# A change to a kernel

A Trainium2 kernel in Tile for eight cores. Each change is traced through the code before it is run; then its result is given, and at the end why.

## The inputs

From the reference program:

~~~python
D_MODEL = 1024
BATCH = 1
SEQ = 1024
DEPTH = 1
EPS = 1e-6
SC_WIDTH = 1024
SC_CONV_WIDTH = 3
SSM_D_INNER = 1024
SSM_HEADDIM = 64
SSM_HEADS = SSM_D_INNER // SSM_HEADDIM
SSM_GROUPS = 4
SSM_HPG = SSM_HEADS // SSM_GROUPS
SSM_STATE = 128
SSM_CONV_WIDTH = 4
SSM_CHUNK = 128
SSM_CONV_DIM = SSM_D_INNER + 2 * SSM_GROUPS * SSM_STATE
GLA_HEADS = 4
GLA_KEY_DIM = D_MODEL // 2
GLA_VAL_DIM = D_MODEL
GLA_HEAD_K = GLA_KEY_DIM // GLA_HEADS
GLA_HEAD_V = GLA_VAL_DIM // GLA_HEADS
GLA_GATE_RANK = 16
GLA_GATE_NORMALIZER = 16.0
GLA_CHUNK = 64
N_BRANCHES = 3
D_FF = 4 * D_MODEL
SPLIT_SIZES = (
    SC_WIDTH, SC_WIDTH, SC_WIDTH,
    SSM_D_INNER, SSM_CONV_DIM, SSM_HEADS,
    GLA_KEY_DIM, GLA_KEY_DIM, GLA_VAL_DIM, GLA_VAL_DIM, GLA_GATE_RANK,
    N_BRANCHES * D_MODEL,
)
IN_WIDTH = 12320
kernel_name = "hybrid_conv_ssd_gla_block"
_drawn_inputs = setup_float32
def setup_float32(seed: int = 0) -> dict:
    key = jax.random.key(0)
    ks = jax.random.split(key, 24)
    f32 = jnp.float32
    def nrm(k, shape, scale):
        return jax.random.normal(k, shape, f32) * scale
    dt0 = jnp.exp(jax.random.uniform(ks[7], (DEPTH, SSM_HEADS), f32, math.log(1e-3), math.log(1e-1)))
    return {
        "x": nrm(ks[0], (BATCH, SEQ, D_MODEL), 1.0),
        "norm_mix_w": 1.0 + nrm(ks[1], (DEPTH, D_MODEL), 0.02),
        "w_in": nrm(ks[2], (DEPTH, D_MODEL, IN_WIDTH), D_MODEL ** -0.5),
        "conv_a_w": nrm(ks[3], (DEPTH, SC_CONV_WIDTH, SC_WIDTH), SC_CONV_WIDTH ** -0.5),
        "w_out_a": nrm(ks[4], (DEPTH, SC_WIDTH, D_MODEL), SC_WIDTH ** -0.5),
        "ssm_conv_w": nrm(ks[5], (DEPTH, SSM_CONV_WIDTH, SSM_CONV_DIM), SSM_CONV_WIDTH ** -0.5),
        "ssm_conv_b": nrm(ks[6], (DEPTH, SSM_CONV_DIM), 0.02),
        "ssm_dt_bias": dt0 + jnp.log(-jnp.expm1(-dt0)),
        "ssm_a_log": jnp.log(jax.random.uniform(ks[8], (DEPTH, SSM_HEADS), f32, 1.0, 16.0)),
        "ssm_d": 1.0 + nrm(ks[9], (DEPTH, SSM_HEADS), 0.1),
        "ssm_norm_w": 1.0 + nrm(ks[10], (DEPTH, SSM_D_INNER), 0.02),
        "w_out_ssm": nrm(ks[11], (DEPTH, SSM_D_INNER, D_MODEL), SSM_D_INNER ** -0.5),
        "gla_w_gk2": nrm(ks[12], (DEPTH, GLA_GATE_RANK, GLA_KEY_DIM), GLA_GATE_RANK ** -0.5),
        "gla_b_gk": nrm(ks[13], (DEPTH, GLA_KEY_DIM), 0.1),
        "gla_norm_w": 1.0 + nrm(ks[14], (DEPTH, GLA_HEAD_V), 0.02),
        "w_out_gla": nrm(ks[15], (DEPTH, GLA_VAL_DIM, D_MODEL), GLA_VAL_DIM ** -0.5),
        "w_o": nrm(ks[16], (DEPTH, D_MODEL, D_MODEL), D_MODEL ** -0.5),
        "norm_mlp_w": 1.0 + nrm(ks[17], (DEPTH, D_MODEL), 0.02),
        "w_mlp_up": nrm(ks[18], (DEPTH, D_MODEL, D_FF), D_MODEL ** -0.5),
        "w_mlp_down": nrm(ks[19], (DEPTH, D_FF, D_MODEL), D_FF ** -0.5),
        "norm_f_w": 1.0 + nrm(ks[20], (D_MODEL,), 0.02),
    }
def setup_float32(seed=0):
    import zlib
    import numpy as np
    out = dict(_drawn_inputs(seed))
    spreads = {}
    factors = {'ssm_conv_b': 4.13,
     'ssm_norm_w': 6.615,
     'gla_b_gk': 4.717,
     'gla_norm_w': 8.0,
     'norm_mlp_w': 3.618,
     'norm_f_w': 2.96}
    for name, (base, spread) in spreads.items():
        noise = np.random.default_rng([zlib.crc32(name.encode()), seed]).standard_normal(out[name].shape)
        drawn = base * np.exp(spread * noise) if base else spread * noise
        out[name] = __import__('jax').numpy.asarray(drawn.astype(out[name].dtype))
    for name, factor in factors.items():
        out[name] = (out[name] * factor).astype(out[name].dtype)
    return out
def setup_inputs():
    return {k: jnp.asarray(v).astype(jnp.bfloat16) for k, v in setup_float32(0).items()}
~~~

## The kernel

This version passes the check below. Parts that the changes do not touch are left out, as marked.

~~~python
from concourse import mybir
import concourse.bass as bass
from concourse.masks import make_identity
from concourse.replica_groups import CoreAddress, get_dma_mask_from_physical, logical_to_physical_core_id
F32, BF = mybir.dt.float32, mybir.dt.bfloat16
AF = mybir.ActivationFunctionType
ALU = mybir.AluOpType
PE = mybir.EngineType.PE
SP = mybir.EngineType.SP
PL = mybir.EngineType.Pool
ALL8 = [list(range(8))]
MC = ("core_a", "core_b", "hbm")
G4 = ("core_b", "hbm")
EPS = 1e-6
OFF_Z, OFF_XS, OFF_B, OFF_C, OFF_DT = 3072, 4096, 5120, 5632, 6144
OFF_Q, OFF_K, OFF_V, OFF_G, OFF_GK, OFF_GATE = 6160, 6672, 7184, 8208, 9232, 9248
def input_shard_spec():
    return {
        "conv_a_w": (None, None, MC),
        "ssm_dt_bias": (None, G4),
        "ssm_a_log": (None, G4),
        "ssm_d": (None, G4),
        "ssm_norm_w": (None, G4),
        "gla_w_gk2": (None, None, G4),
        "gla_b_gk": (None, G4),
    }
def kernel(tc, ins, outs):
    nc = tc.nc
    pid = nc.partition_id()
    w_in = ins["w_in"]
    mm = nc.tensor.matmul
    V, S, P = nc.vector, nc.scalar, nc.gpsimd
    def wcols(start, n):
        return w_in[0, :, bass.ds(start, n)].rearrange("(k p) c -> p k c", p=128)
    with (
        tc.manual_schedule(engines={PE, SP, PL}),
        tc.sbuf_pool(name="long", bufs=1) as L,
    ):
        slot = [L.tile([128, 8, 1024], BF, name="slot%d" % i) for i in range(7)]
        xs, wA = slot[4], slot[5][:, :, 0:384].rearrange("p k (b c) -> p k b c", c=128)
        for j in range(8):
            nc.sync.dma_start(out=xs[:, j, :], in_=ins["x"][0, 128 * j:128 * j + 128, :])
            if j in (1, 2, 3):
                nc.sync.dma_start(out=wA[:, :, j - 1, :], in_=wcols(1024 * (j - 1) + pid * 128, 128))
        vp = L.tile([19, 128], BF, name="vp")
        nc.scalar.dma_start(out=vp[0:8, :], in_=ins["norm_mix_w"][0, :].rearrange("(a b) -> a b", b=128))
        nc.scalar.dma_start(out=vp[8:16, :], in_=ins["norm_mlp_w"][0, :].rearrange("(a b) -> a b", b=128))
        nc.scalar.dma_start(out=vp[16:19, :], in_=ins["conv_a_w"][0, :, :])
        ident = L.tile([128, 128], BF, name="ident")
        make_identity(nc, ident[:])
        neghalf = L.tile([128, 1], F32, name="neghalf")
        P.memset(neghalf[:], -0.5)
        negone = L.tile([128, 1], F32, name="negone")
        P.memset(negone[:], -1.0)
        recvA = L.tile([128, 8, 128], BF, name="recvA")
        recvY = L.tile([128, 8, 2, 128], BF, name="recvY")
        sendY = L.tile([128, 8, 2, 128], BF, name="sendY")
        recvG = L.tile([128, 8, 5, 128], BF, name="recvG")
        VT = L.tile([128, 19], F32, name="VT")
        ob = sendY[:].rearrange("p a b c -> p (a b c)")[:, 0:1024]
        def rstd_of(pool, ms, eps, tag, e=-0.5):
            r = pool.tile([128, 1], F32, name="rs_" + tag)
            P.tensor_scalar(r[:], ms, eps, None, ALU.add)
            P.tensor_tensor(r[:], r[:], (neghalf if e == -0.5 else negone)[:], ALU.pow)
            return r
        def load_rows(t, src, behind=None):
            v = src.rearrange("(k p) c -> p k c", p=128)
            for i in range(2):
                d = nc.sync.dma_start(out=t[:, 4 * i:4 * i + 4, :], in_=v[:, 4 * i:4 * i + 4, :])
                if behind is not None:
                    tc.add_manual_dep(d.ins, behind.ins.name, mybir.DependencyInfo(mybir.DependencyClass.Sync, mybir.DependencyReason.DATA), reason="bulk load behind the exchange")
            return t
        def upw(i):
            return ins["w_mlp_up"][0, :, 1024 * i:1024 * i + 1024]
        def gate(b, c, n):
            if b == 0 and c < 4:
                return recvG[:, c:c + n, 0, :]
            p0 = 16 + 8 * b + c
            return recvG[:].rearrange("p a b c -> p (a b) c")[:, p0:p0 + n, :]
        def body(a, cc):
            with tc.sbuf_pool(name="h", bufs=1) as H:
                hT = H.tile([128, 8, 1024], BF, name="hT")
                body2(a, cc, hT)
        def body2(a, cc, hT):
            acc = hT[:, 0:2, :].rearrange("p a b -> p (a b)").bitcast(F32).rearrange("p (a b) -> p a b", b=128)
            sA, sY, sG = cc.sems
            g = nc.s_assert_within(pid - 4 * a, 0, 3, skip_runtime_bounds_check_because="inside the arm of this half of the cores")
            ng = (1, 5)[a]
            with tc.sbuf_pool(name="s1", bufs=1) as A:
                sendA = A.tile([128, 8, 128], BF, name="sendA")
                sendG = A.tile([128, 8, ng, 128], BF, name="sendG")
                T = lambda n, shape, d=BF: (n, A.tile(shape, d, name=n))
# ... lines 93 to 98 left out
                if a == 0:
                    C = dict(common + [
# ... lines 101 to 112 left out
                else:
                    C = dict(common + [
# ... lines 115 to 130 left out
                (ssm_loads, gla_loads)[a](nc, ins, g, wcols, C)
                woA = load_rows(slot[0], ins["w_out_a"][0])
                woB = load_rows(slot[1], ins["w_out_ssm"][0])
                woC = load_rows(slot[2], ins["w_out_gla"][0])
                wo = load_rows(slot[3], ins["w_o"][0])
                up2 = load_rows(slot[6], upw(2))
                with (
                    tc.sbuf_pool(name="s1w", bufs=2) as W,
                    tc.psum_pool(name="ps0", bufs=2) as Q0,
                ):
                    UA = W.tile([128, 1026], BF, name="UA", bufs=1)
                    diagA = W.tile([128, 3, 128], BF, name="diagA", bufs=1)
                    V.memset(UA[:, 0:2], 0.0)
                    pv = Q0.tile([128, 19], BF, name="pv", bufs=1)
                    nc.tensor.transpose(pv[:], vp[:], ident[0:19, 0:19])
                    V.tensor_copy(VT[:], pv[:])
                    for k in range(3):
                        V.tensor_scalar(diagA[:, k, :], ident[:], VT[:, 16 + k:17 + k], None, ALU.mult)
                    def stageT(j):
                        junk = W.tile([128, 1024], BF, name="junk")
                        ss = W.tile([128, 1], F32, name="ssx")
                        S.activation(junk[:], xs[:, j, :], AF.Square, scale=1.0 / 32, accum_out=ss[:])
                        r = rstd_of(W, ss[:], EPS, "x")
                        dr = W.tile([128, 128], BF, name="dr")
                        V.tensor_scalar(dr[:], ident[:], r[:], None, ALU.mult)
                        pt = Q0.tile([128, 8, 128], F32, name="pt")
                        for k in range(8):
                            mm(pt[:, k, :], lhsT=xs[:, j, 128 * k:128 * k + 128], rhs=dr[:], start=True, stop=True)
                        for q in range(2):
                            V.tensor_tensor(hT[:, 4 * q:4 * q + 4, 128 * j:128 * j + 128], pt[:, 4 * q:4 * q + 4, :], VT[:, 4 * q:4 * q + 4].unsqueeze(2).to_broadcast([128, 4, 128]), ALU.mult)
                    def stageA(j):
                        pa = Q0.tile([128, 3, 128], F32, name="pa")
                        for b in range(3):
                            for k in range(8):
                                mm(pa[:, b, :], lhsT=wA[:, k, b, :], rhs=hT[:, k, 128 * j:128 * j + 128], start=(k == 0), stop=(k == 7))
                        ax = W.tile([128, 2, 128], BF, name="ax")
                        S.copy(ax[:], pa[:, 0:2, :])
                        V.tensor_tensor(UA[:, 2 + 128 * j:130 + 128 * j], pa[:, 2, :], ax[:, 0, :], ALU.mult)
                        return ax
                    def stageA2(j, ax):
                        pu = Q0.tile([128, 128], F32, name="pu", bufs=1)
                        for k in range(3):
                            mm(pu[:], lhsT=diagA[:, k, :], rhs=UA[:, 128 * j + k:128 * j + k + 128], start=(k == 0), stop=(k == 2))
                        V.tensor_tensor(sendA[:, j, :], pu[:], ax[:, 1, :], ALU.mult)
                    stageT(0)
                    stageT(1)
                    early = (ssm_early, gla_early)[a](nc, C, hT, ident, Q0)
                    prev = None
                    for j in range(8):
                        cur = stageA(j)
                        if j in early:
                            early[j]()
                        if j + 2 < 8:
                            stageT(j + 2)
                        if prev is not None:
                            stageA2(j - 1, prev)
                        prev = cur
                    stageA2(7, prev)
                    early[8]()
                up = [load_rows(slot[4 + i], upw(i)) for i in range(2)]
                inc = cc.remote_dma_broadcast_einops(recvA[:], sendA[:], remote_sem=sA, rearrange="R p S f -> S p R f")
                cc.wait_inc(sA, inc, acquire=[recvA[:]])
                def t_out(pool, psum, yn, j, nw):
                    po = psum.tile([128, 2, 128], BF, name="pto", bufs=1)
                    for t in range(2):
                        nc.tensor.transpose(po[:, t, :], yn[:, 128 * t:128 * t + 128], ident[:])
                    for t in range(2):
                        S.activation(sendY[:, j, t, :], po[:, t, :], AF.Copy, scale=nw[:, t:t + 1])
                incs = []
                def send_g():
                    incs.append(cc.remote_dma_broadcast_einops(recvG[:, :, 0:ng, :], sendG[:], remote_sem=sG, rearrange="R p S t f -> S p R t f"))
                pyA = []
                def proj_a(m0, psum, n):
                    for c in range(m0, m0 + n):
                        if c % 4 == 0:
                            pyA.append(psum.tile([128, 4, 128], F32, name="pbig", bufs=2))
                        for k in range(8):
                            mm(pyA[-1][:, c % 4, :], lhsT=woA[:, k, 128 * c:128 * c + 128], rhs=recvA[:, k, :], start=(k == 0), stop=(k == 7))
                def finish(last):
                    inc = cc.remote_dma_broadcast_einops(recvY[:], sendY[:], remote_sem=sY, rearrange="R p S t f -> S p R t f")
                    cc.wait_inc(sY, inc, acquire=[recvY[:]])
                    cc.wait_inc(sG, incs[0], acquire=[recvG[:]])
                    for h in range(2):
                        e = V.scalar_tensor_tensor(acc[:, 4 * h:4 * h + 4, :], gate(0, 4 * h, 4), 1.0, pyA[h][:], ALU.add, ALU.mult)
                        tc.add_manual_dep(e.ins, last.ins.name, mybir.DependencyInfo(mybir.DependencyClass.NoSync, mybir.DependencyReason.DATA), reason="merge behind the last chunk")
                (ssm_arm, gla_arm)[a](tc, nc, g, C, hT, ident, sendY, sendG, rstd_of, t_out, proj_a, send_g, finish)
                sent = cc.last_trigger
            with (
                tc.sbuf_pool(name="row", bufs=1, reuse_waits="tile") as R,
            ):
                slotb = R.tile([128, 8, 1024], BF, name="slotb")
                xown = R.tile([128, 1024], BF, name="xown")
                dx = nc.sync.dma_start(out=xown[:], in_=ins["x"][0, bass.ds(pid * 128, 128), :])
                tc.add_manual_dep(dx.ins, sent.ins.name, mybir.DependencyInfo(mybir.DependencyClass.Sync, mybir.DependencyReason.DATA), reason="load behind the exchange")
                nfb = R.tile([128, 1024], BF, name="nfb")
                nc.sync.dma_start(out=nfb[:], in_=ins["norm_f_w"][:].unsqueeze(0).to_broadcast([128, 1024]))
                mT = R.tile([128, 8, 128], BF, name="mT")
                x1 = R.tile([128, 1024], F32, name="x1")
                with tc.psum_pool(name="psr", bufs=3, reuse_waits="tile") as QR, tc.sbuf_pool(name="roww", bufs=2, reuse_waits="tile") as RW:
                    up.append(up2)
                    up.append(load_rows(slot[0], upw(3), sent))
                    dnw = lambda i: ins["w_mlp_down"][0, 1024 * i:1024 * i + 1024, :]
                    dn = [load_rows(slotb, dnw(0), sent)]
                    for b, (w, rhs) in enumerate((
                        (woB, lambda k: recvY[:, k // 2, k % 2, :]),
                        (woC, lambda k: recvY[:, 4 + k // 2, k % 2, :]),
                    ), 1):
                        n = 4 // b
                        for h in range(2 * b):
                            py = QR.tile([128, n, 128], F32, name="py")
                            for m in range(n):
                                c = 128 * (n * h + m)
                                for k in range(8):
                                    mm(py[:, m, :], lhsT=w[:, k, c:c + 128], rhs=rhs(k), start=(k == 0), stop=(k == 7))
                            hs = slice(n * h, n * h + n)
                            tmp = RW.tile([128, n, 128], F32, name="tmp")
                            V.scalar_tensor_tensor(tmp[:], gate(b, n * h, n), 1.0, py[:], ALU.add, ALU.mult)
                            V.tensor_tensor((mT if b == 2 else acc)[:, hs, :], tmp[:], acc[:, hs, :], ALU.add)
                        dn.append(load_rows(slot[b], dnw(b), sent))
                    dn.append(load_rows(hT, dnw(3), sent))
                    def hpiece(n):
                        pt2 = QR.tile([128, 2, 128], BF, name="pt2", bufs=2)
                        for t in range(2):
                            c = 256 * n + 128 * t
                            nc.tensor.transpose(pt2[:, t, :], x1b[:, c:c + 128], ident[:])
                        V.tensor_tensor(h2T[:, 2 * n:2 * n + 2, :], pt2[:], VT[:, 8 + 2 * n:10 + 2 * n].unsqueeze(2).to_broadcast([128, 2, 128]), ALU.mult)
                    aT = R.tile([128, 32, 128], BF, name="aT")
                    ss2 = R.tile([128, 4], F32, name="ss2")
                    x1b = R.tile([128, 1024], BF, name="x1b")
                    h2T = R.tile([128, 8, 128], BF, name="h2T")
                    def wo_mm(px, n, ks):
                        for k in ks:
                            mm(px[:], lhsT=mT[:, k, :], rhs=wo[:, k, 256 * n:256 * n + 256], start=(k == 0), stop=(k == 7))
                    def wo_out(px, n):
                        ns = slice(256 * n, 256 * n + 256)
                        V.scalar_tensor_tensor(x1[:, ns], px[:], 0.5, xown[:, ns], ALU.mult, ALU.add)
                        S.copy(x1b[:, ns], x1[:, ns])
                    px = [QR.tile([128, 256], F32, name="px", bufs=2) for n in range(2)]
                    for ks in (range(0, 6), range(6, 8)):
                        for n in range(2):
                            wo_mm(px[n], n, ks)
                    wo_out(px[0], 0)
                    wo_out(px[1], 1)
                    for n in (2, 3):
                        p = QR.tile([128, 256], F32, name="px", bufs=2)
                        wo_mm(p, n, range(8))
                        wo_out(p, n)
                        if n == 2:
                            hpiece(0)
                            hpiece(1)
                    hpiece(2)
                    pu0 = QR.tile([128, 4, 128], F32, name="py")
                    def up0(ks):
                        for f in range(4):
                            for k in ks:
                                mm(pu0[:, f, :], lhsT=up[0][:, k, 128 * f:128 * f + 128], rhs=h2T[:, k, :], start=(k == 0 and f == 0), stop=(k == 7 and f == 3))
# ... lines 287 to 289 left out
                    rl = R.tile([128, 4, 128], BF, name="rl0")
                    S.activation(rl[:], pu0[:], AF.Relu)
                    V.tensor_tensor(aT[:, 0:4, :], rl[:], rl[:], ALU.mult)
                    for n in range(4):
                        ns = slice(256 * n, 256 * n + 256)
                        jk = RW.tile([128, 256], BF, name="jk", bufs=1)
                        S.activation(jk[:], x1[:, ns], AF.Square, scale=1.0 / 32, accum_out=ss2[:, n:n + 1])
                    sst = R.tile([128, 1], F32, name="sst")
                    V.reduce_sum(sst[:], ss2[:], mybir.AxisListType.X)
                    r1q = rstd_of(R, sst[:], EPS, "m", -1.0)
                with tc.psum_pool(name="psm", bufs=3, reuse_waits="tile") as QM, tc.sbuf_pool(name="mlpw", bufs=3, reuse_waits="tile") as MW:
                    for f4 in range(1, 8):
                        pu = QM.tile([128, 4, 128], F32, name="pu2")
                        w = up[f4 // 2]
                        for f in range(4):
                            c = 512 * (f4 % 2) + 128 * f
                            for k in range(8):
                                mm(pu[:, f, :], lhsT=w[:, k, c:c + 128], rhs=h2T[:, k, :], start=(k == 0), stop=(k == 7))
                        rl = MW.tile([128, 4, 128], BF, name="rl")
                        S.activation(rl[:], pu[:], AF.Relu)
                        V.tensor_tensor(aT[:, 4 * f4:4 * f4 + 4, :], rl[:], rl[:], ALU.mult)
                    pd = [QM.tile([128, 512], F32, name="pd%d" % n, bufs=1) for n in range(2)]
                    x2 = R.tile([128, 1024], F32, name="x2")
                    pd2 = QM.tile([128, 256], F32, name="pd2", bufs=1)
                    x2w = R.tile([128, 1024], F32, name="x2w")
                    ss3 = R.tile([128, 3], F32, name="ss3")
                    for i, (lo, n) in enumerate(((0, 512), (512, 256), (768, 256))):
                        ns = slice(lo, lo + n)
                        po = (pd[0][:], pd[1][:, 0:256], pd2[:])[i]
                        for kt in range(32):
                            mm(po, lhsT=aT[:, kt, :], rhs=dn[kt // 8][:, kt % 8, ns], start=(kt == 0), stop=(kt == 31))
                        V.scalar_tensor_tensor(x2[:, ns], po, r1q[:], x1[:, ns], ALU.mult, ALU.add)
                        jk = MW.tile([128, 512], BF, name="jk2")
                        S.activation(jk[:, 0:n], x2[:, ns], AF.Square, scale=1.0 / 32, accum_out=ss3[:, i:i + 1])
                        V.tensor_tensor(x2w[:, ns], x2[:, ns], nfb[:, ns], ALU.mult)
                    sst3 = R.tile([128, 1], F32, name="sst3")
                    V.reduce_sum(sst3[:], ss3[:], mybir.AxisListType.X)
                    r3 = rstd_of(R, sst3[:], EPS, "f")
                    V.tensor_scalar(ob[:, 0:640], x2w[:, 0:640], r3[:], None, ALU.mult)
                    S.activation(ob[:, 640:1024], x2w[:, 640:1024], AF.Copy, scale=r3[:])
        with tc.collective(replica_groups=ALL8, shared_outs=[recvA[:], recvY[:], recvG[:]], sems=3) as cc:
            with tc.If(pid < 4) as cmp:
                body(0, cc)
            with cmp.Else():
                body(1, cc)
        og = slot[4]
        with tc.collective(replica_groups=ALL8, shared_outs=[og[:]], sems=1) as cc:
            (recv,) = cc.sems
            for arm in tc.SwitchCoreId([PL], n=128):
                root = arm.logical - arm.logical % 8
                phys = [logical_to_physical_core_id(root + r, 0) for r in range(8)]
                to = CoreAddress.from_physical(phys[0])
                masks = [get_dma_mask_from_physical(p, phys[0]) for p in phys]
                r = arm.logical % 8
                cc.remote_dma(og[:, r, :], ob, remote_sem=recv, pid=to.pnc, routing_id=to.rid, dma_engine_mask=masks[r])
                if r == 0:
                    cc.wait_inc(recv, sum(m.bit_count() for m in masks), acquire=[og[:]])
        nc.sync.dma_start(out=outs[0][0, :, :].rearrange("(r p) f -> p r f", p=128), in_=og[:])
def ssm_loads(nc, ins, g, wcols, C):
    wd, wx, wz, wg, vs, brow, hp = C["w3"], C["w0"], C["w1"], C["w2"], C["vs"], C["brow"], C["hp"]
    ld = nc.sync.dma_start
    ld(out=wd[:, :, 0:4], in_=wcols(g * 4 + OFF_DT, 4))
    for i, n in enumerate(("ssm_dt_bias", "ssm_a_log", "ssm_d")):
        ld(out=hp[:, i, :], in_=ins[n][0:1, :].to_broadcast([128, 4]))
    ld(out=wx[:, :, 0:256], in_=wcols(g * 256 + OFF_XS, 256))
    ld(out=wx[:, :, 256:384], in_=wcols(g * 128 + OFF_B, 128))
    ld(out=wx[:, :, 384:512], in_=wcols(g * 128 + OFF_C, 128))
    cw, cb = ins["ssm_conv_w"], ins["ssm_conv_b"]
    for t, base in enumerate((g * 256, g * 256 + 128, g * 128 + 1024, g * 128 + 1536)):
        ld(out=vs[4 * t:4 * t + 4, :], in_=cw[0, :, bass.ds(base, 128)])
    ld(out=vs[16:18, :], in_=ins["ssm_norm_w"][0, :].rearrange("(a b) -> a b", b=128))
    ld(out=brow[:, 0:256], in_=cb[0:1, bass.ds(g * 256, 256)])
    ld(out=brow[:, 256:384], in_=cb[0:1, bass.ds(g * 128 + 1024, 128)])
    ld(out=brow[:, 384:512], in_=cb[0:1, bass.ds(g * 128 + 1536, 128)])
    ld(out=wz[:], in_=wcols(g * 256 + OFF_Z, 256))
    ld(out=wg[:, :, 0:128], in_=wcols(g * 128 + OFF_GATE, 128))
def gla_loads(nc, ins, h, wcols, C):
    wk, wqk, wv, wg, gk2, vg_ = C["w3"], C["w1"], C["w0"], C["w2"], C["gk2"], C["vs"]
    ld = nc.sync.dma_start
    ld(out=wk[:], in_=wcols(OFF_GK, 16))
    ld(out=gk2[:], in_=ins["gla_w_gk2"][0, :, :])
    ld(out=vg_[0:1, :], in_=ins["gla_b_gk"][0:1, :])
    ld(out=vg_[1:3, :], in_=ins["gla_norm_w"][0, :].rearrange("(a b) -> a b", b=128))
    ld(out=wg[:], in_=wcols(h * 640 + (OFF_GATE + 512), 640))
    ld(out=wqk[:, :, 0:128], in_=wcols(h * 128 + OFF_Q, 128))
    ld(out=wqk[:, :, 128:256], in_=wcols(h * 128 + OFF_K, 128))
    ld(out=wv[:, :, 0:256], in_=wcols(h * 256 + OFF_V, 256))
    ld(out=wv[:, :, 256:512], in_=wcols(h * 256 + OFF_G, 256))
def ssm_early(nc, C, hT, ident, Q0):
    mm = nc.tensor.matmul
    V, S, P = nc.vector, nc.scalar, nc.gpsimd
    P.memset(C["triU"][:], 1.0)
    P.affine_select(out=C["triU"][:], in_=C["triU"][:], compare_op=ALU.is_ge, fill=0.0, base=0, pattern=[[1, 128]], channel_multiplier=-1)
# ... lines 383 to 385 left out
    P.affine_select(out=C["mneg"][:], in_=C["mneg"][:], compare_op=ALU.is_ge, fill=-1e30, base=0, pattern=[[1, 128]], channel_multiplier=-1)
    dv, dt, dta, Aexp, hp, wd = C["dv"], C["dt"], C["dta"], C["Aexp"], C["hp"], C["w3"]
    v84 = lambda t, n=8: t.rearrange("p (j h) -> p j h", h=4)
    bc = lambda t, n: t.unsqueeze(1).to_broadcast([128, n, 4])
    def half(c):
        pd = Q0.tile([128, 16], F32, name="pv", bufs=1)
        for i in range(4):
            j = 4 * c + i
            for k in range(8):
                mm(pd[:, 4 * i:4 * i + 4], lhsT=hT[:, k, 128 * j:128 * j + 128], rhs=wd[:, k, 0:4], start=(k == 0), stop=(k == 7))
        V.tensor_tensor(v84(dv[:, 16 * c:16 * c + 16]), v84(pd[:]), bc(hp[:, 0, :], 4), ALU.add)
    def fin():
        S.activation(dt[:], dv[:], AF.Softplus)
        S.activation(Aexp[:], hp[:, 1, :], AF.Exp)
        V.scalar_tensor_tensor(v84(dta[:]), v84(dt[:]), -1.0, bc(Aexp[:], 8), ALU.mult, ALU.mult)
    return {4: lambda: half(0), 7: lambda: half(1), 8: fin}
def gla_early(nc, C, hT, ident, Q0):
    mm = nc.tensor.matmul
    V, S, P = nc.vector, nc.scalar, nc.gpsimd
    gl, G, gm, es, VG = C["gl"], C["G"], C["gm"], C["es"], C["VG"]
    P.memset(C["mask"][:], 1.0)
    P.affine_select(out=C["mask"][:], in_=C["mask"][:], compare_op=ALU.is_ge, fill=0.0, base=0, pattern=[[1, 128]], channel_multiplier=-1)
    P.memset(C["rst"][:], 1.0)
    P.memset(C["rst"][:, :, 0:1], 0.0)
    def low(c):
        if c == 0:
            pv = Q0.tile([128, 3], BF, name="pv", bufs=1)
            nc.tensor.transpose(pv[:], C["vs"][0:3, :], ident[0:3, 0:3])
            V.tensor_copy(VG[:], pv[:])
            V.tensor_scalar(C["nw"][:], VG[:, 1:3], 0.5, None, ALU.mult)
            V.tensor_scalar(C["nb"][:], VG[:, 0:1], -1.0, None, ALU.mult)
        cs = slice(512 * c, 512 * c + 512)
        p = Q0.tile([16, 512], F32, name="pv", bufs=1)
        for k in range(8):
            mm(p[:], lhsT=C["w3"][:, k, :], rhs=hT[:, k, cs], start=(k == 0), stop=(k == 7))
        S.copy(gl[:, cs], p[:])
    def chain(c):
        cs, c4 = slice(512 * c, 512 * c + 512), slice(4 * c, 4 * c + 4)
        sp = C["sp%d" % c]
        p = Q0.tile([128, 512], F32, name="pv", bufs=1)
        mm(p[:], lhsT=C["gk2"][:], rhs=gl[:, cs], start=True, stop=True)
        S.activation(sp[:], p[:], AF.Softplus, scale=-1.0, bias=C["nb"][:])
        V.tensor_tensor_scan(G[:].rearrange("p a b -> p (a b)"), C["rst"][:].rearrange("p a b -> p (a b)"), sp[:], 0.0, ALU.mult, ALU.add)
        V.tensor_copy(gm[:, 0, c4], G[:, :, 127])
        V.tensor_tensor(gm[:, 1, c4], G[:, :, 127], G[:, :, 63], ALU.subtract)
        V.tensor_copy(gm[:, 2, c4], G[:, :, 63])
        D = sp[:].rearrange("p (a b) -> p a b", b=128)
        V.tensor_tensor(D, G[:], gm[:, 2, c4].unsqueeze(2).to_broadcast([128, 4, 128]), ALU.subtract)
        S.activation(C["Ek"][:, c4, :], D, AF.Exp, scale=1.0 / 16)
        S.activation(C["Eq"][:, c4, :], D, AF.Exp, scale=-1.0 / 16)
        S.activation(es[:, :, c4], gm[:, :, c4], AF.Exp, scale=-1.0 / 16)
    return {4: lambda: low(0), 5: lambda: chain(0), 6: lambda: low(1), 7: lambda: chain(1), 8: lambda: None}
def ssm_arm(tc, nc, g, C, hT, ident, sendY, sendG, rstd_of, t_out, proj_a, send_g, finish):
    mm = nc.tensor.matmul
    V, S, P = nc.vector, nc.scalar, nc.gpsimd
    with (
        tc.sbuf_pool(name="sa", bufs=1, reuse_waits="tile") as A,
        tc.sbuf_pool(name="sw", bufs=2, reuse_waits="tile") as W,
        tc.psum_pool(name="sps", bufs=1, reuse_waits="tile") as Q,
    ):
        wd, wx, wz, wg = C["w3"], C["w0"], C["w1"], C["w2"]
        vs, brow, hp, onesb, mneg, triU, ones = C["vs"], C["brow"], C["hp"], C["onesb"], C["mneg"], C["triU"], C["ones"]
        sel = A.tile([96, 32], BF, name="sel")
        V.tensor_tensor(sel[:], ident[0:96, 0:32], ident[0:96, 32:64], ALU.add)
        V.tensor_tensor(sel[:], sel[:], ident[0:96, 64:96], ALU.add)
        U = A.tile([128, 4, 1027], BF, name="U")
        V.memset(U[:, :, 0:3], 0.0)
        dt, dta = C["dt"], C["dta"]
        st = {}
        Sst = A.tile([128, 256], F32, name="Sst")
        bs = lambda j: slice(128 * j, 128 * j + 128)
        hb = lambda t, j: t[:, 4 * j:4 * j + 4].unsqueeze(2).to_broadcast([128, 4, 64])
        v464 = lambda t: t.rearrange("p (h c) -> p h c", c=64)
        def proj(j):
            px = Q.tile([128, 4, 128], F32, name="pbig", bufs=2)
            for t in range(4):
                for k in range(8):
                    mm(px[:, t, :], lhsT=wx[:, k, bs(t)], rhs=hT[:, k, bs(j)], start=(k == 0), stop=(k == 7))
            S.copy(U[:, :, 3 + 128 * j:131 + 128 * j], px[:])
        def zproj(j):
            pz = Q.tile([128, 256], F32, name="pbig", bufs=2)
            for k in range(8):
                mm(pz[:], lhsT=hT[:, k, bs(j)], rhs=wz[:, k, :], start=(k == 0), stop=(k == 7))
            tz = W.tile([128, 256], BF, name="tz", bufs=1)
            S.activation(tz[:], pz[:], AF.Tanh, scale=0.5)
            sz = W.tile([128, 256], BF, name="sz", bufs=3)
            V.scalar_tensor_tensor(sz[:], tz[:], 1.0, pz[:], ALU.add, ALU.mult)
            st["sz", j] = sz
        def gproj(j):
            pg = Q.tile([128, 128], F32, name="pbig", bufs=2)
            for k in range(8):
                mm(pg[:], lhsT=wg[:, k, 0:128], rhs=hT[:, k, bs(j)], start=(k == 0), stop=(k == 7))
            S.activation(sendG[:, j, 0, :], pg[:], AF.Tanh, scale=0.5)
        def conv(j):
            p1 = Q.tile([128, 384], F32, name="pc1")
# ... lines 481 to 484 left out
            p2 = Q.tile([128, 2, 128], F32, name="pc2")
# ... lines 486 to 489 left out
            t2 = W.tile([128, 2, 128], BF, name="t2", bufs=1)
            S.activation(t2[:], p2[:], AF.Tanh)
            s2 = W.tile([128, 2, 128], BF, name="s2")
            V.scalar_tensor_tensor(s2[:], t2[:], 1.0, p2[:], ALU.add, ALU.mult)
            t1 = W.tile([128, 384], BF, name="t1", bufs=1)
            S.activation(t1[:], p1[:], AF.Tanh)
            s1 = W.tile([128, 384], BF, name="s1")
            V.scalar_tensor_tensor(s1[:], t1[:], 1.0, p1[:], ALU.add, ALU.mult)
            xdt = W.tile([128, 256], BF, name="xdt")
            V.tensor_tensor(v464(xdt[:]), v464(s1[:, 0:256]), hb(dt, j), ALU.mult)
            xde = W.tile([128, 256], BF, name="xde")
            P.tensor_tensor(v464(xde[:]), v464(xdt[:]), hb(de, j), ALU.mult)
            xD = W.tile([128, 256], BF, name="xD")
            P.tensor_tensor(v464(xD[:]), v464(s1[:, 0:256]), hp[:, 2, :].unsqueeze(2).to_broadcast([128, 4, 64]), ALU.mult)
            st["s1", j], st["s2", j], st["xdt", j], st["xde", j], st["xD", j] = s1, s2, xdt, xde, xD
        def seg(j):
            pg = Q.tile([128, 4, 128], F32, name="pseg")
            mm(pg[:], lhsT=ident[:], rhs=mneg[:].unsqueeze(1).to_broadcast([128, 4, 128]), start=True, stop=False)
            mm(pg[:], lhsT=A3N[:], rhs=sel[:, 4 * j:4 * j + 4].unsqueeze(2).to_broadcast([96, 4, 128]), start=False, stop=False)
            for h in range(4):
                mm(pg[:, h, :], lhsT=sel[:, 4 * j + h:4 * j + h + 1].to_broadcast([96, 128]), rhs=A3T[:], start=False, stop=(h == 3))
            E = W.tile([128, 4, 128], BF, name="E")
            S.activation(E[:], pg[:], AF.Exp)
            st["E", j] = E
        def cbm(j):
            pc = Q.tile([128, 128], F32, name="pmisc")
            s2 = st["s2", j]
            mm(pc[:], lhsT=s2[:, 0, :], rhs=s2[:, 1, :], start=True, stop=True)
            M = W.tile([128, 4, 128], BF, name="M")
            V.tensor_tensor(M[:], st["E", j][:], pc[:].unsqueeze(1).to_broadcast([128, 4, 128]), ALU.mult)
            st["M", j] = M
        def ystage(j):
            s1, s2, M, xdt = st["s1", j], st["s2", j], st["M", j], st["xdt", j]
            py = Q.tile([128, 2, 256], F32, name="py")
            if j > 0:
                mm(py[:, 1, :], lhsT=s2[:, 1, :], rhs=st["Sb", j][:], start=True, stop=True)
            mm(py[:, 0, :], lhsT=ident[:], rhs=st["xD", j][:], start=True, stop=False)
            for h in range(4):
                mm(py[:, 0, 64 * h:64 * h + 64], lhsT=M[:, h, :], rhs=xdt[:, 64 * h:64 * h + 64], start=False, stop=(h == 3))
            if j < 7:
                ps = Q.tile([128, 256], F32, name="pmisc")
                mm(ps[:], lhsT=s1[:, 256:384], rhs=st["xde", j][:], start=True, stop=True)
                if j == 0:
                    V.tensor_copy(Sst[:], ps[:])
                else:
                    P.tensor_tensor(v464(Sst[:]), v464(Sst[:]), hb(cd, j), ALU.mult)
                    V.tensor_tensor(Sst[:], Sst[:], ps[:], ALU.add)
                Sb = W.tile([128, 256], BF, name="Sb")
                S.copy(Sb[:], Sst[:])
                st["Sb", j + 1] = Sb
            yz = W.tile([128, 256], F32, name="yz", bufs=1)
            if j > 0:
                V.tensor_tensor(v464(yz[:]), v464(py[:, 1, :]), hb(ea, j), ALU.mult)
                V.tensor_tensor(yz[:], yz[:], py[:, 0, :], ALU.add)
                V.tensor_tensor(yz[:], yz[:], st["sz", j][:], ALU.mult)
            else:
                V.tensor_tensor(yz[:], py[:, 0, :], st["sz", j][:], ALU.mult)
            jk = W.tile([128, 256], BF, name="jk")
            ss = W.tile([128, 1], F32, name="ss")
            S.activation(jk[:], yz[:], AF.Square, scale=1.0 / 16, accum_out=ss[:])
            r = rstd_of(W, ss[:], 4 * EPS, "y")
            yn = W.tile([128, 256], BF, name="yn", bufs=3)
            st["last"] = V.tensor_scalar(yn[:], yz[:], r[:], None, ALU.mult)
            st["yn", j] = yn
        proj(0)
        zproj(0)
        pac = Q.tile([128, 64], F32, name="pmisc")
        mm(pac[:, 0:32], lhsT=triU[:], rhs=dta[:], start=True, stop=True)
        mm(pac[:, 32:64], lhsT=ones[:], rhs=dta[:], start=True, stop=True)
        ac = A.tile([128, 64], F32, name="ac")
        V.tensor_copy(ac[:], pac[:])
        A3 = A.tile([128, 3, 32], BF, name="A3")
        r1 = A.tile([128, 32], F32, name="r1")
# ... lines 563 to 566 left out
        pvs = Q.tile([128, 18], BF, name="pmisc")
        nc.tensor.transpose(pvs[:], vs[:], ident[0:18, 0:18])
        VS = A.tile([128, 18], F32, name="VS")
        V.tensor_copy(VS[:], pvs[:])
        dg = A.tile([128, 4, 4, 128], BF, name="dg")
        for t in range(4):
            for k in range(4):
                c = 4 * t + k
                V.tensor_scalar(dg[:, t, k, :], ident[:], VS[:, c:c + 1], 0.5, ALU.mult, ALU.mult)
        V.tensor_scalar(brow[:], brow[:], 0.5, None, ALU.mult)
        proj(1)
        pa3 = Q.tile([96, 128], BF, name="pmisc")
        nc.tensor.transpose(pa3[:], A3[:].rearrange("p a b -> p (a b)"), ident[:])
        A3T = A.tile([96, 128], BF, name="A3T")
        V.tensor_copy(A3T[:], pa3[:])
        A3N = A.tile([96, 128], BF, name="A3N")
        V.tensor_scalar(A3N[:], pa3[:], -1.0, None, ALU.mult)
        ea = A.tile([128, 32], F32, name="ea")
        S.activation(ea[:], ac[:, 0:32], AF.Exp)
        cd = A.tile([128, 32], F32, name="cd")
        S.activation(cd[:], ac[:, 32:64], AF.Exp)
        de = A.tile([128, 32], F32, name="de")
        V.tensor_tensor(de[:], ac[:, 32:64], ac[:, 0:32], ALU.subtract)
        S.activation(de[:], de[:], AF.Exp)
        for j in range(8):
# ... lines 592 to 594 left out
            elif j == 6:
                gproj(0)
            else:
                gproj(1)
                gproj(2)
# ... lines 600 to 602 left out
            if j < 7:
                zproj(j + 1)
            else:
                gproj(3)
            cbm(j)
# ... lines 608 to 620 left out
def gla_arm(tc, nc, h, C, hT, ident, sendY, sendG, rstd_of, t_out, proj_a, send_g, finish):
    mm = nc.tensor.matmul
    V, S, P = nc.vector, nc.scalar, nc.gpsimd
    with (
        tc.sbuf_pool(name="ga", bufs=1, reuse_waits="tile") as A,
        tc.sbuf_pool(name="gw", bufs=2, reuse_waits="tile") as W,
        tc.psum_pool(name="gps", bufs=1, reuse_waits="tile") as Q,
    ):
        wk, wqk, wv, wg = C["w3"], C["w1"], C["w0"], C["w2"]
        mask = C["mask"]
        scb = []
        for i in range(2):
            t = A.tile([128, 128], BF, name="scb%d" % i)
# ... lines 634 to 637 left out
        Sst = A.tile([128, 256], F32, name="Sg")
        bs = lambda j: slice(128 * j, 128 * j + 128)
        def qk(j):
            p = Q.tile([128, 2, 128], F32, name="pqk")
            for t in range(2):
                for k in range(8):
                    mm(p[:, t, :], lhsT=wqk[:, k, bs(t)], rhs=hT[:, k, bs(j)], start=(k == 0), stop=(k == 7))
            kt = W.tile([128, 128], BF, name="kt")
            V.tensor_tensor(kt[:], p[:, 1, :], Ek[:, j, :], ALU.mult)
            qt = W.tile([128, 128], BF, name="qt")
            V.scalar_tensor_tensor(qt[:], p[:, 0, :], 128.0 ** -0.5, Eq[:, j, :], ALU.mult, ALU.mult)
            st["qt", j], st["kt", j] = qt, kt
        def vg(j, bank="pbig", bufs=2):
            p = Q.tile([128, 512], F32, name=bank, bufs=bufs)
            for k in range(8):
                mm(p[:], lhsT=hT[:, k, bs(j)], rhs=wv[:, k, :], start=(k == 0), stop=(k == 7))
            v = W.tile([128, 256], BF, name="v")
            S.copy(v[:], p[:, 0:256])
            tg = W.tile([128, 256], BF, name="tg")
            S.activation(tg[:], p[:, 256:512], AF.Tanh, scale=0.5)
            sg = W.tile([128, 256], BF, name="sg")
            V.scalar_tensor_tensor(sg[:], tg[:], 1.0, p[:, 256:512], ALU.add, ALU.mult)
            st["v", j], st["sg", j] = v, sg
        def gates(j, bank="pbig", bufs=2):
            p = Q.tile([128, 4, 128], F32, name=bank, bufs=bufs)
            for t in range(4):
                for k in range(8):
                    mm(p[:, t, :], lhsT=wg[:, k, bs(t)], rhs=hT[:, k, bs(j)], start=(k == 0), stop=(k == 7))
            S.activation(sendG[:, j, 0:4, :], p[:], AF.Tanh, scale=0.5)
        def gate5(c):
            p = Q.tile([128, 512], F32, name="pbig", bufs=2)
            for k in range(8):
                mm(p[:], lhsT=wg[:, k, 512:640], rhs=hT[:, k, 512 * c:512 * c + 512], start=(k == 0), stop=(k == 7))
            S.activation(sendG[:, 4 * c:4 * c + 4, 4, :], p[:].rearrange("p (a b) -> p a b", b=128), AF.Tanh, scale=0.5)
        def sc(j):
            qt, kt = st["qt", j], st["kt", j]
            pk = Q.tile([128, 128], BF, name="pmisc")
            nc.tensor.transpose(pk[:], kt[:], ident[:])
            kl = W.tile([128, 128], BF, name="kl")
            V.tensor_copy(kl[:], pk[:])
            st["kl", j] = kl
            p = Q.tile([128, 512], F32, name="psc")
# ... lines 680 to 684 left out
        def ostage(j):
            v = st["v", j]
            po = Q.tile([128, 512], F32, name="po")[:, 0:256]
# ... lines 688 to 690 left out
            if j < 7:
                pkv = Q.tile([128, 512], F32, name="pkv")[:, 0:256]
# ... lines 693 to 695 left out
                else:
                    tmp = W.tile([128, 256], F32, name="tmpk", bufs=1)
                    S.activation(tmp[:], pkv, AF.Copy, scale=es[:, 1, j:j + 1])
                    V.scalar_tensor_tensor(Sst[:], Sst[:], es[:, 0, j:j + 1], tmp[:], ALU.mult, ALU.add)
                Sq = W.tile([128, 256], BF, name="Sq")
                V.tensor_scalar(Sq[:], Sst[:], es[:, 2, j + 1:j + 2], None, ALU.mult)
                st["Sq", j + 1] = Sq
            jk = W.tile([128, 256], BF, name="jkg", bufs=1)
            ss = W.tile([128, 1], F32, name="ssg")
            S.activation(jk[:], po, AF.Square, scale=1.0 / 16, accum_out=ss[:])
            r = rstd_of(W, ss[:], EPS, "o")
            yn = W.tile([128, 256], BF, name="yng", bufs=3)
# ... lines 708 to 733 left out
~~~

## The check

Each version is built for the chip and then run in the instruction-level simulator with its race detector on. The run must end, and the outputs must be finite and agree with the reference within bounds. A version can fail by a data race, a semaphore race, a deadlock, NaN or inf, wrong values, a read of memory that it has not written, or a refusal by the build. The simulator fills memory that was never written with NaN and refuses most reads of bytes that still belong to an earlier tile. Tile gives a tile its slot at its first write; tiles of one tag take their slots in the order in which the code first writes them, while other ready work may be reordered; a deadlock over slots is found when the kernel is built.

## Change 1, to the kernel above

~~~diff
--- before.py
+++ after.py
@@ -57,6 +57,9 @@
         sendY = L.tile([128, 8, 2, 128], BF, name="sendY")
         recvG = L.tile([128, 8, 5, 128], BF, name="recvG")
         VT = L.tile([128, 19], F32, name="VT")
+        rk = L.tile([128, 8], F32, name="rk")
+        ogA = nc.dram_tensor("ogA", [8, 128, 512], BF)
+        ogB = nc.dram_tensor("ogB", [8, 128, 512], BF)
         ob = sendY[:].rearrange("p a b c -> p (a b c)")[:, 0:1024]
         def rstd_of(pool, ms, eps, tag, e=-0.5):
             r = pool.tile([128, 1], F32, name="rs_" + tag)
@@ -83,7 +86,7 @@
                 body2(a, cc, hT)
         def body2(a, cc, hT):
             acc = hT[:, 0:2, :].rearrange("p a b -> p (a b)").bitcast(F32).rearrange("p (a b) -> p a b", b=128)
-            sA, sY, sG = cc.sems
+            sA, sY, sG = cc.sems[0:3]
             g = nc.s_assert_within(pid - 4 * a, 0, 3, skip_runtime_bounds_check_because="inside the arm of this half of the cores")
             ng = (1, 5)[a]
             with tc.sbuf_pool(name="s1", bufs=1) as A:
@@ -260,19 +263,19 @@
                     h2T = R.tile([128, 8, 128], BF, name="h2T")
                     def wo_mm(px, n, ks):
                         for k in ks:
-                            mm(px[:], lhsT=mT[:, k, :], rhs=wo[:, k, 256 * n:256 * n + 256], start=(k == 0), stop=(k == 7))
+                            mm(px, lhsT=mT[:, k, :], rhs=wo[:, k, 256 * n:256 * n + 256], start=(k == 0), stop=(k == 7))
                     def wo_out(px, n):
                         ns = slice(256 * n, 256 * n + 256)
-                        V.scalar_tensor_tensor(x1[:, ns], px[:], 0.5, xown[:, ns], ALU.mult, ALU.add)
+                        V.scalar_tensor_tensor(x1[:, ns], px, 0.5, xown[:, ns], ALU.mult, ALU.add)
                         S.copy(x1b[:, ns], x1[:, ns])
-                    px = [QR.tile([128, 256], F32, name="px", bufs=2) for n in range(2)]
+                    px = [QR.tile([128, 512], F32, name="px", bufs=2)[:, 0:256] for n in range(2)]
                     for ks in (range(0, 6), range(6, 8)):
                         for n in range(2):
                             wo_mm(px[n], n, ks)
                     wo_out(px[0], 0)
                     wo_out(px[1], 1)
                     for n in (2, 3):
-                        p = QR.tile([128, 256], F32, name="px", bufs=2)
+                        p = QR.tile([128, 512], F32, name="px", bufs=2)[:, 0:256]
                         wo_mm(p, n, range(8))
                         wo_out(p, n)
                         if n == 2:
@@ -297,54 +300,69 @@
                     sst = R.tile([128, 1], F32, name="sst")
                     V.reduce_sum(sst[:], ss2[:], mybir.AxisListType.X)
                     r1q = rstd_of(R, sst[:], EPS, "m", -1.0)
-                with tc.psum_pool(name="psm", bufs=3, reuse_waits="tile") as QM, tc.sbuf_pool(name="mlpw", bufs=3, reuse_waits="tile") as MW:
                     for f4 in range(1, 8):
-                        pu = QM.tile([128, 4, 128], F32, name="pu2")
+                        pu = QR.tile([128, 4, 128], F32, name="py")
                         w = up[f4 // 2]
                         for f in range(4):
                             c = 512 * (f4 % 2) + 128 * f
                             for k in range(8):
                                 mm(pu[:, f, :], lhsT=w[:, k, c:c + 128], rhs=h2T[:, k, :], start=(k == 0), stop=(k == 7))
-                        rl = MW.tile([128, 4, 128], BF, name="rl")
+                        rl = RW.tile([128, 4, 128], BF, name="rl", bufs=3)
                         S.activation(rl[:], pu[:], AF.Relu)
                         V.tensor_tensor(aT[:, 4 * f4:4 * f4 + 4, :], rl[:], rl[:], ALU.mult)
-                    pd = [QM.tile([128, 512], F32, name="pd%d" % n, bufs=1) for n in range(2)]
                     x2 = R.tile([128, 1024], F32, name="x2")
-                    pd2 = QM.tile([128, 256], F32, name="pd2", bufs=1)
-                    x2w = R.tile([128, 1024], F32, name="x2w")
-                    ss3 = R.tile([128, 3], F32, name="ss3")
+                    x2w = R.tile([128, 512], F32, name="x2w")
+                    ss3 = R.tile([128, 4], F32, name="ss3")
+                    P.memset(ss3[:, 3:4], EPS)
                     for i, (lo, n) in enumerate(((0, 512), (512, 256), (768, 256))):
                         ns = slice(lo, lo + n)
-                        po = (pd[0][:], pd[1][:, 0:256], pd2[:])[i]
+                        po = QR.tile([128, 512], F32, name="px", bufs=2)[:, 0:n]
                         for kt in range(32):
                             mm(po, lhsT=aT[:, kt, :], rhs=dn[kt // 8][:, kt % 8, ns], start=(kt == 0), stop=(kt == 31))
                         V.scalar_tensor_tensor(x2[:, ns], po, r1q[:], x1[:, ns], ALU.mult, ALU.add)
-                        jk = MW.tile([128, 512], BF, name="jk2")
+                        jk = RW.tile([128, 512], BF, name="jk2")
                         S.activation(jk[:, 0:n], x2[:, ns], AF.Square, scale=1.0 / 32, accum_out=ss3[:, i:i + 1])
-                        V.tensor_tensor(x2w[:, ns], x2[:, ns], nfb[:, ns], ALU.mult)
-                    sst3 = R.tile([128, 1], F32, name="sst3")
-                    V.reduce_sum(sst3[:], ss3[:], mybir.AxisListType.X)
-                    r3 = rstd_of(R, sst3[:], EPS, "f")
-                    V.tensor_scalar(ob[:, 0:640], x2w[:, 0:640], r3[:], None, ALU.mult)
-                    S.activation(ob[:, 640:1024], x2w[:, 640:1024], AF.Copy, scale=r3[:])
-        with tc.collective(replica_groups=ALL8, shared_outs=[recvA[:], recvY[:], recvG[:]], sems=3) as cc:
-            with tc.If(pid < 4) as cmp:
-                body(0, cc)
-            with cmp.Else():
-                body(1, cc)
-        og = slot[4]
-        with tc.collective(replica_groups=ALL8, shared_outs=[og[:]], sems=1) as cc:
-            (recv,) = cc.sems
+                        if i == 0:
+                            V.tensor_tensor(ob[:, 0:512], x2[:, ns], nfb[:, ns], ALU.mult)
+                            to_rank0(cc, cc.sems[3], lambda r: ogA[r], ob[:, 0:512], ogA[:])
+                        else:
+                            V.tensor_tensor(x2w[:, lo - 512:lo - 512 + n], x2[:, ns], nfb[:, ns], ALU.mult)
+                    r3 = R.tile([128, 1], F32, name="r3")
+                    V.reduce_sum(r3[:], ss3[:], mybir.AxisListType.X)
+                    P.tensor_tensor(r3[:], r3[:], neghalf[:], ALU.pow)
+                    V.tensor_scalar(ob[:, 512:832], x2w[:, 0:320], r3[:], None, ALU.mult)
+                    S.activation(ob[:, 832:1024], x2w[:, 320:512], AF.Copy, scale=r3[:])
+                    to_rank0(cc, cc.sems[4], lambda r: rk[:, r:r + 1], r3[:], rk[:])
+                    to_rank0(cc, cc.sems[5], lambda r: ogB[r], ob[:, 512:1024], ogB[:])
+                    if a == 0:
+                        with tc.If(pid < 1):
+                            sa = slot[4][:, :, 0:512]
+                            ov = outs[0][0, :, :].rearrange("(r p) f -> p r f", p=128)
+                            for q in range(2):
+                                nc.sync.dma_start(out=sa[:, 4 * q:4 * q + 4, :], in_=ogA[4 * q:4 * q + 4].rearrange("r p f -> p r f"))
+                            for r in range(8):
+                                if r % 3 == 2:
+                                    S.activation(sa[:, r, :], sa[:, r, :], AF.Copy, scale=rk[:, r:r + 1])
+                                else:
+                                    V.tensor_scalar(sa[:, r, :], sa[:, r, :], rk[:, r:r + 1], None, ALU.mult)
+                            for q in range(2):
+                                nc.sync.dma_start(out=ov[:, 4 * q:4 * q + 4, 0:512], in_=sa[:, 4 * q:4 * q + 4, :])
+                            nc.sync.dma_start(out=outs[0][0, :, 512:1024].rearrange("(r p) f -> r p f", p=128), in_=ogB[:])
+        def to_rank0(cc, sem, dst, src, whole):
             for arm in tc.SwitchCoreId([PL], n=128):
                 root = arm.logical - arm.logical % 8
                 phys = [logical_to_physical_core_id(root + r, 0) for r in range(8)]
                 to = CoreAddress.from_physical(phys[0])
                 masks = [get_dma_mask_from_physical(p, phys[0]) for p in phys]
                 r = arm.logical % 8
-                cc.remote_dma(og[:, r, :], ob, remote_sem=recv, pid=to.pnc, routing_id=to.rid, dma_engine_mask=masks[r])
+                cc.remote_dma(dst(r), src, remote_sem=sem, pid=to.pnc, routing_id=to.rid, dma_engine_mask=masks[r])
                 if r == 0:
-                    cc.wait_inc(recv, sum(m.bit_count() for m in masks), acquire=[og[:]])
-        nc.sync.dma_start(out=outs[0][0, :, :].rearrange("(r p) f -> p r f", p=128), in_=og[:])
+                    cc.wait_inc(sem, sum(m.bit_count() for m in masks), acquire=[whole])
+        with tc.collective(replica_groups=ALL8, shared_outs=[recvA[:], recvY[:], recvG[:], ogA[:], ogB[:], rk[:]], sems=6) as cc:
+            with tc.If(pid < 4) as cmp:
+                body(0, cc)
+            with cmp.Else():
+                body(1, cc)
 def ssm_loads(nc, ins, g, wcols, C):
     wd, wx, wz, wg, vs, brow, hp = C["w3"], C["w0"], C["w1"], C["w2"], C["vs"], C["brow"], C["hp"]
     ld = nc.sync.dma_start
~~~

### Trace

1. The hunks in order.
   - `rk` [128, 8] F32 is added in pool `long`; `ogA` and `ogB` are added as DRAM tensors [8, 128, 512] BF.
   - `cc.sems[0:3]` replaces the unpacking of all semaphores.
   - `px` becomes a 512-wide F32 tile sliced to 256 columns.
   - Pools `psm` and `mlpw` go. `pu` moves to tag `py`, `rl` and `jk2` move to `roww`, and the down outputs move to tag `px`.
   - `x2w` halves to 512 columns. `ss3` gains a column holding EPS, and `r3` is formed from it.
   - `to_rank0` is called three times on semaphores 3, 4 and 5. An `If(pid < 1)` block scales and stores.
   - The second collective and its store from `og` go. The one collective left has six shared outputs and `sems=6`.

2. PSUM: does the merged pool fit? `py` has 3 slots of 4*128*4 = 2048 bytes, one bank each. `pt2` has 2 slots and `px` has 2. The total is 7 of 8 banks. A 256-column F32 tile was already padded to a bank, so widening `px` costs nothing.

3. Tag `px` order is wo n=0, n=1, n=2, n=3, then down i=0, 1, 2.
   - i=0 takes the slot of n=2, i=1 that of n=3, and i=2 that of i=0.
   - The reader of i=0 is `V.scalar_tensor_tensor(x2[:, ns], po, r1q[:], ...)`, issued before the matmuls of i=2. It waits on no later writer.
   - `r1q` is made on Pool before the f4 loop, so the first release cannot wait on anything later.
   - Tag `py` runs the six merge tiles, then `pu0` and then f4=1..7 through 3 slots, each of these last eight freed by its `Relu`. No cycle over slots appears.

4. Accumulation flags: does `start=(k == 0)` for each f in one bank spoil a neighbour? Group f ends at k=7 before f+1 starts, and clearing bits leaves the finished data in place, as the Trainium skill states under PSUM. The down groups each own a bank, with 32 matmuls from kt=0 to kt=31. The sums are right.

5. SBUF space near the limit, in bytes.
   - Pool `long`: 7*16384 = 114688; vp 256, ident 256, the two constants 64, recvA 2048, recvY 4096, sendY 4096, recvG 10240, VT 96, rk 32. Total 135872.
   - hT 16384 gives 152256.
   - Pool `row`: slotb 16384; xown, nfb and mT 6144; x1 4096; aT 8192; x1b and h2T 4096; rl0 1024; x2 4096; x2w 2048; ss2, sst, rs_m, ss3 and r3 160. Total 46240, giving 198496.
   - Pool `roww`: tmp 4096, jk 512, rl 3072, jk2 2048. Total 9728, giving 208224.
   - The usable space is about 208 KiB, so about 4,600 bytes remain by the printed tiles. Lines 287 to 289 are unseen.

6. Column arithmetic.
   - `ob[:, 0:512]` comes from i=0. For i=1, `lo - 512` is 0 with n=256. For i=2 it is 256, ending at 512. `x2w` is filled exactly.
   - `ob[:, 512:832]` takes 320 columns and `ob[:, 832:1024]` takes 192, from `x2w[:, 320:512]`. The widths agree.

7. Is the norm the same? The three `accum_out` columns sum to the mean square because the scale is 1/32. Column 3 holds EPS from `P.memset(ss3[:, 3:4], EPS)`, so `reduce_sum` yields ms + EPS. The `pow` with `neghalf` gives the reciprocal root. The first half travels unscaled and is multiplied by `rk[:, r:r + 1]` on rank 0, row block by row block. One more bf16 rounding is the only numerical difference.

8. Who writes `rk` and `ogA` before they are read? Each core r sends `r3[:]` to `rk[:, r:r + 1]` and `ob[:, 0:512]` to `ogA[r]`, for r=0..7, rank 0 included. Rank 0 waits for `sum(m.bit_count() for m in masks)` on each semaphore. Every transfer has its own semaphore (3, 4, 5), so no increment of one can meet another's wait. The sum is the full count of all eight senders, which the Trainium skill requires for landed data. `acquire=[whole]` ties the readers to the wait.

9. Could a peer write `ogA`, `ogB` or `rk` too early? None aliases a slot with an earlier use, and all are in `shared_outs` of the collective that the arms run in. The old `og` lived in `slot[4]`, which needed a separate collective; that need is gone with it. Remote DMA into HBM is a case that the Trainium skill names among remote writes, and GpSimd may issue it.

10. Does Pool order deadlock? On rank 0 it runs the ss3 memset, the ogA send and wait, the r3 pow, the rk send and wait, then the ogB send and wait. The ogA wait needs peers' first sends. Those need their own down matmuls, `r1q`, `x1` and `nfb`. A peer r=1..7 waits on none of semaphores 3 to 5, so its three sends need nothing of rank 0's gather. Rank 0's own sends precede each of its waits. Every wait is met.

11. `to_rank0` is defined after `body2` but before the collective that calls `body`, so the name is bound. In the arm a=1 the r == 0 case is traced but never taken at run time, since pid is 4 to 7 there.

12. Source overwrites. `ob[:, 0:512]` aliases the first quarter of `sendY`, whose broadcast may still be reading. The write by V is to the same tile and is ordered by the tile's access history, through the `ob` view. While the ogA send reads columns 0:512, later writes touch 512:1024 only. `r3` is written by V, then in place by Pool, and only read afterwards.

13. `slot[4]` as `sa`: its last readers are the up matmuls of f4=1 (`up[0]`, since 1 // 2 = 0). The load into `sa` is a tracked write after those reads. It lies within the slot: 8 blocks, columns 0:512. Scaling uses ScalarE for r = 2 and 5 and VectorE otherwise, on disjoint blocks, each with an SBUF F32 [128, 1] scalar, which is legal.

14. Are the final stores complete? q=0 and q=1 write rows 0..511 and 512..1023 of columns 0:512 from `sa`. The ogB copy writes columns 512:1024 with shapes [8, 128, 512] on both sides. Other cores no longer write `outs[0]`. Before, they stored a `slot[4]` that did not hold the gathered result, so only rank 0's output can have been meaningful.

15. Weighing: no certain fault was found. The riskiest new access is the SP read of `ogA` and `ogB` in DRAM. It is closed by `cc.wait_inc(sem, sum(m.bit_count() for m in masks), acquire=[whole])`, provided that the acquire orders a plain DRAM tensor as it does an SBUF tile. A race there, or a builder refusal over DRAM shared outputs or the nested switch, is the remaining doubt. The forecast is that the version should pass.

Verdict before the run: it passes the check (chance of passing: 75 in 100).

### Result

The version passed the check.

## Why change 1 passed

A near version produced NaN or inf:

~~~text
concourse.bass_interp.WorkerFailure: Worker process crashed during simulation: 2 (exit code 1), 3 (exit code 1), 4 (exit code 1)
Worker 2 raised bass_rust.NonfiniteError: ogA has 262144 nan elements, 100%
(The other workers' errors are in this exception's `raised`, and on stderr.)
~~~

From that version to this one:

~~~diff
--- before.py
+++ after.py
@@ -336,16 +336,17 @@
                     to_rank0(cc, cc.sems[5], lambda r: ogB[r], ob[:, 512:1024], ogB[:])
                     if a == 0:
-                        sa = slot[4][:, :, 0:512]
-                        ov = outs[0][0, :, :].rearrange("(r p) f -> p r f", p=128)
-                        for q in range(2):
-                            nc.sync.dma_start(out=sa[:, 4 * q:4 * q + 4, :], in_=ogA[4 * q:4 * q + 4].rearrange("r p f -> p r f"))
-                        for r in range(8):
-                            if r % 3 == 2:
-                                S.activation(sa[:, r, :], sa[:, r, :], AF.Copy, scale=rk[:, r:r + 1])
-                            else:
-                                V.tensor_scalar(sa[:, r, :], sa[:, r, :], rk[:, r:r + 1], None, ALU.mult)
-                        for q in range(2):
-                            nc.sync.dma_start(out=ov[:, 4 * q:4 * q + 4, 0:512], in_=sa[:, 4 * q:4 * q + 4, :])
-                        nc.sync.dma_start(out=outs[0][0, :, 512:1024].rearrange("(r p) f -> r p f", p=128), in_=ogB[:])
+                        with tc.If(pid < 1):
+                            sa = slot[4][:, :, 0:512]
+                            ov = outs[0][0, :, :].rearrange("(r p) f -> p r f", p=128)
+                            for q in range(2):
+                                nc.sync.dma_start(out=sa[:, 4 * q:4 * q + 4, :], in_=ogA[4 * q:4 * q + 4].rearrange("r p f -> p r f"))
+                            for r in range(8):
+                                if r % 3 == 2:
+                                    S.activation(sa[:, r, :], sa[:, r, :], AF.Copy, scale=rk[:, r:r + 1])
+                                else:
+                                    V.tensor_scalar(sa[:, r, :], sa[:, r, :], rk[:, r:r + 1], None, ALU.mult)
+                            for q in range(2):
+                                nc.sync.dma_start(out=ov[:, 4 * q:4 * q + 4, 0:512], in_=sa[:, 4 * q:4 * q + 4, :])
+                            nc.sync.dma_start(out=outs[0][0, :, 512:1024].rearrange("(r p) f -> r p f", p=128), in_=ogB[:])
         def to_rank0(cc, sem, dst, src, whole):
             for arm in tc.SwitchCoreId([PL], n=128):
~~~

The weakest place is the read of `ogA` on cores other than rank 0. `to_rank0` sends every core's half only to `phys[0]`, so `ogA`, `ogB` and `rk` are filled on rank 0 alone. The arm `a == 0` is taken by cores 0 to 3, because the outer branch is `tc.If(pid < 4)`.

In the near version the tail stood directly under `if a == 0:`, so cores 1 to 3 also ran `nc.sync.dma_start(..., in_=ogA[4 * q:4 * q + 4]...)`. There `ogA` had never been written. The message says so: `ogA has 262144 nan elements, 100%`. One load covers 4*128*512 = 262144 elements, all NaN, on worker 2, and workers 3 and 4 crashed too. Likely the worker numbers count from 1, which makes the three exactly cores 1 to 3.

`with tc.If(pid < 1):` keeps the loads, the scaling and the stores on core 0. There `cc.wait_inc(sem, sum(m.bit_count() for m in masks), acquire=[whole])` holds each later read of the named buffer until all eight sends have landed, with one semaphore per transfer. The wait is declared only where `r == 0`, on the core that receives the data.

On a chip. No chip run of this version is shown, and a pass in the simulator leaves that open.

The trace in hindsight. The forecast was right. Step 8 gives the ordering on rank 0, and step 14 comes nearest to the real risk with "Other cores no longer write `outs[0]`". Neither says that cores 1 to 3 would read `ogA` unwritten without the inner `If`, and step 15 ranks `cc.wait_inc` as the closing line.

Step 10 is false in "Pool order deadlock? On rank 0 it runs the ss3 memset, the ogA send and wait": by default `wait_inc` executes nothing and holds no engine. Later accesses of the acquired buffer wait.

The run settles the doubts of step 15: DRAM shared outputs and the nested switch build, and no race is reported.

To carry over. When a gather to one rank is moved inside a branch that several cores take, check for each core in that branch whether the buffer it reads is filled on that core, besides checking the wait on the receiving rank.
